# A change to a kernel

A Trainium2 kernel in raw Bass. Each change is traced through the code before it is run; then its result is given, and at the end why.

## The inputs

From the reference program:

~~~python
D_MODEL = 1024
BATCH = 1
SEQ = 512
DEPTH = 1
FOURIER_GROUPS = 4
FOURIER_WIDTH = D_MODEL // 2
FOURIER_GROUP_DIM = FOURIER_WIDTH // FOURIER_GROUPS
MLA_HEADS = 8
QK_NOPE_DIM = 64
QK_ROPE_DIM = 32
V_HEAD_DIM = (D_MODEL // 2) // MLA_HEADS
Q_LORA_RANK = 384
KV_LORA_RANK = 256
Q_BLOCK = 128
ROPE_THETA = 10000.0
D_FF = 2816
NORM_EPS = 1e-6
N_ADA = 9
W_IN_COLS = FOURIER_WIDTH + Q_LORA_RANK + KV_LORA_RANK + QK_ROPE_DIM + 2 * D_MODEL
SPLIT_1 = FOURIER_WIDTH
SPLIT_2 = SPLIT_1 + Q_LORA_RANK
SPLIT_3 = SPLIT_2 + KV_LORA_RANK
SPLIT_4 = SPLIT_3 + QK_ROPE_DIM
HEAD_DIM = 64
NSA_HEADS = 8
NSA_KV = 2
DSA_HEADS = 8
IDX_HEADS = 4
IDX_DIM = 64
CMP_LEN = 32
CMP_STRIDE = 16
CMP_HIDDEN = 2 * HEAD_DIM
SLC_LEN = 64
SLC_TOPN = 16
WIN = 512
DSA_TOPK = 256
D_FF_2 = 4 * D_MODEL
D_MIX = (NSA_HEADS + DSA_HEADS) * HEAD_DIM
EPS = 1e-6
SLC_Q_BLOCK = 16
NEG = -1e30
NSA_COLS = [NSA_HEADS * HEAD_DIM] + [NSA_KV * HEAD_DIM] * 6 + [NSA_HEADS * 3]
D_IN = sum(IN_COLS)
def setup_inputs(seed=0):
    out = dict(first_inputs(seed))
    for name, value in second_inputs(seed + 1).items():
        if name != "x":
            out[name + "_2"] = value
    return out
def setup_inputs(seed=0):
    import zlib
    import numpy as np
    out = dict(_drawn_inputs(seed))
    spreads = {}
    factors = {'ada_b': 4.127,
     'ffn1_norm': 8.0,
     'mix_norm': 8.0,
     'q_norm': 8.0,
     'w_q_up': 8.0,
     'kv_norm': 8.0,
     'w_kv_up': 4.817,
     'w_mla_out': 4.517,
     'ffn2_norm': 8.0,
     'b_ada_2': 3.469,
     'g_pre_mix_2': 4.467,
     'g_post_mix_2': 8.0,
     'g_pre_ffn_2': 8.0,
     'g_post_ffn_2': 8.0,
     'cmp_pe_k_2': 8.0,
     'cmp_pe_v_2': 56.514,
     'cmp_w1_k_2': 3.105,
     'cmp_w2_k_2': 3.165}
    for name, (base, spread) in spreads.items():
        noise = np.random.default_rng([zlib.crc32(name.encode()), seed]).standard_normal(out[name].shape)
        drawn = base * np.exp(spread * noise) if base else spread * noise
        out[name] = __import__('jax').numpy.asarray(drawn.astype(out[name].dtype))
    for name, factor in factors.items():
        out[name] = (out[name] * factor).astype(out[name].dtype)
    return out
~~~

## The kernel

This version passes the check below. Parts that the changes do not touch are left out, as marked.

~~~python
from contextlib import ExitStack
import numpy as np
import concourse.bass as bass
from concourse import mybir
F32 = mybir.dt.float32
F32R = mybir.dt.float32r
I32 = mybir.dt.int32
ALU = mybir.AluOpType
ACT = mybir.ActivationFunctionType
AX = mybir.AxisListType.X
P = 128
D = 1024
T = 512
NC = D // P
NQ = T // P
D_FF = 2816
D_FF_2 = 4096
FOURIER, Q_RANK, KV_RANK, ROPE_1 = 512, 384, 256, 32
MLA_HEADS, NOPE, V_DIM = 8, 64, 64
QK = NOPE + ROPE_1
NSA_HEADS, NSA_KV, HD = 8, 2, 64
IDX_HEADS = 4
CMP_LEN, CMP_STRIDE = 32, 16
# ... lines 24 to 35 left out
I2 = dict(qn=0, kc=512, vc=640, ks=768, vs=896, kw=1024, vw=1152, gl=1280, qd=1304, kd=1816, vd=1880,
          qi=1944, ki=2200, wi=2264)
# ... lines 38 to 63 left out
V_FFN1, V_MIX, V_FFN2, V_FINAL, V_QN, V_KVN, V_ADA1 = 0, 8, 16, 24, 32, 35, 37
V_ADA2, V_PREMIX, V_POSTMIX, V_PREFFN, V_POSTFFN = 128, 176, 184, 192, 200
V_PE = 256
A_FFN1, A_MIX, A_FFN2, A_PREMIX, A_POSTMIX, A_PREFFN, A_POSTFFN, A_G1, A_G3 = range(0, 72, 8)
X_INIT, X_F1A, X_F1B, X_MIX, X_F2A, X_F2B, X_FINAL, X_ATT, X_END = range(0, 72, 8)
def constants():
# ... lines 70 to 80 left out
    for qc in range(NQ):
        n = np.arange(32)[None, :]
        seen = (n * CMP_STRIDE + CMP_LEN - 1 <= qc * P + p) & (n < N_CMP)
# ... lines 84 to 92 left out
    norm = (T * P) ** -0.5
    dft_s = np.stack([np.cos(s) * norm, -np.sin(s) * norm]).astype(np.float32)
# ... lines 95 to 101 stand in the diff
        if at is None:
            at = used[0]
            used[0] += -(-n // 32) * 32
        return nc.alloc_sbuf_tensor_at(name, shape, dt, offset=at)
    def sem(name):
        return ctx.enter_context(nc.semaphore(name))
    raw = place("raw", [P, 2, SLOT])
    w_hi = place("w_hi", [P, 2, SLOT], F32R)
    w_lo = place("w_lo", [P, 2, SLOT], F32R)
# ... lines 111 to 130 stand in the diff
        assert arena + kb * KB <= end, kb
        return int(arena + kb * KB)
    x_nat = place("x_nat", [P, NQ, D], at=at(0))
    vnat = place("vnat", [P, 3, P], at=at(16))
    pe_nat = place("pe_nat", [32, 2, P], at=at(18))
# ... lines 136 to 144 left out
    lat = place("lat", [P, 5, T], at=at(36))
    kr_raw = place("kr_raw", [QK, T], at=at(86))
    sq_sum2 = place("sq_sum2", [P, T], at=at(88))
# ... lines 148 to 171 left out
    o_nat2 = place("o_nat2", [P, NQ, D], at=at(46))
# ... lines 173 to 182 left out
    hid_nat = place("hid_nat", [HD, 2, P], at=at(65.5))
    c8 = place("c8", [P, 4, 8], at=at(67.5))
# ... lines 185 to 195 stand in the diff
    o_nat = place("o_nat", [P, NQ, D], at=at(0))
    pos1 = place("pos1", [P, T], I32, at=at(44))
    pos2 = place("pos2", [P, T], I32, at=at(86.5))
    ps = ctx.enter_context(nc.psum_tensor("ps", [P, 8, 512], F32))
    B_ADA, B_NORM, B_NORM2 = 4, 5, 6
    id_in, row_summed, row_ready = sem("id_in"), sem("row_summed"), sem("row_ready")
    c_in = sem("c_in")
    start_in = [sem(f"start_in{q}") for q in range(ADA_START)]
    raw_in = [sem("raw_in0"), sem("raw_in1")]
    hi_done = sem("hi_done")
    split_done = sem("split_done")
    tile_used = sem("tile_used")
    x_in = [sem(f"x_in{j}") for j in range(4)]
    kst_in, vec_in, pos_in, w2_in = sem("kst_in"), sem("vec_in"), sem("pos_in"), sem("w2_in")
    set_up = sem("set_up")
    x_tr, vec_tr, vec_ready, c_ready = sem("x_tr"), sem("vec_tr"), sem("vec_ready"), sem("c_ready")
    ada_in = [sem("ada_in0"), sem("ada_in1")]
# ... lines 213 to 220 stand in the diff
    f3 = {s: sem(f"ffn3_{s}") for s in ("relu", "sq", "hid")}
    win_mm, win_hi, win_free = sem("win_mm"), sem("win_hi"), sem("win_free")
    ang, sin_done = sem("ang"), sem("sin_done")
    rp_mm, rp_raw, rp_rot, rp_out = sem("rp_mm"), sem("rp_raw"), sem("rp_rot"), sem("rp_out")
    kv_mm, kv_ev, kr_copied = sem("kv_mm"), sem("kv_ev"), sem("kr_copied")
    at_s, at_nm, at_exp, at_tr, at_ev, at_pv, at_o, at_sum, at_pt = (sem(f"at_{s}") for s in ("s", "nm", "exp", "tr", "ev", "pv", "o", "sum", "pt"))
    o_hi_done, o_lo_done = sem("o_hi_done"), sem("o_lo_done")
    gate_mm, gate_done, yb_mm, yb_read, yb_sum, yb_hi, yb_lo = (
        sem(s) for s in ("gate_mm", "gate_done", "yb_mm", "yb_read", "yb_sum", "yb_hi", "yb_lo"))
    wo_mm = sem("wo_mm")
    nat_mm, nat_sig, nat_ev = sem("nat_mm"), sem("nat_sig"), sem("nat_ev")
    ix_mm, ix_relu, ix_acc = sem("ix_mm"), sem("ix_relu"), sem("ix_acc")
    vc_ev, blk_t, blk_hi_done, blk_lo_done = sem("vc_ev"), sem("blk_t"), sem("blk_hi_done"), sem("blk_lo_done")
    cm_o, cm_o_ev = sem("cmp_o"), sem("cmp_o_ev")
    cm_hid, cm_hid_ev, blk_clear = sem("cm_hid"), sem("cm_hid_ev"), sem("blk_clear")
    cm_gelu, cm_kv, cm_kv_ev = sem("cm_gelu"), sem("cm_kv"), sem("cm_kv_ev")
    cm_s, cm_sub, cm_exp, cm_p, cm_tr, cm_ev = (sem(f"cmp_{s}") for s in ("s", "sub", "exp", "p", "tr", "ev"))
    out_tr, out_ev, out_done = sem("out_tr"), sem("out_ev"), sem("out_done")
# ... lines 239 to 248 stand in the diff
    def w2d(w):
        return w.rearrange("o (k p) m -> p (o k) m", p=P)
    def tile_plan():
        t = {}
        w_in, w_in2 = w2d(a["w_in"]), w2d(a["w_in_2"])
        def whole(src):
            return [(src, 0, src.shape[2], 0)], src.shape[1], src.shape[2]
        for j, (c0, n) in enumerate(((IN_Q, 256), (IN_Q + 256, 256), (IN_KV + P, P + ROPE_1), (0, 256), (256, 256))):
# ... lines 257 to 269 left out
        def parts(*names):
            loads, c = [], 0
            for name, n in names:
                first = I2[name] if isinstance(name, str) else I2[name[0]] + name[1]
# ... lines 274 to 286 left out
        for j, name in enumerate(("cmp_w1_k_2", "cmp_w1_v_2")):
            src = a[name].rearrange("o (l d) j -> d (o l) j", d=HD)
# ... lines 289 to 309 left out
    def signal(ins, s, i, per, tiles=1):
        ins.then_inc(tile_used, tiles) if i % per == per - 1 else ins.then_inc(s, 1)
# ... lines 312 to 324 left out
    def _(sp):
# ... lines 326 to 345 left out
        def load_gu(n0, i, w, it0, u, first=False):
            if not first:
                sp.wait_ge(split_done, n0 + 2 * i + u - 1)
            src = w[:, :, bass.ds((i + it0) * 256, 256)]
# ... lines 350 to 399 left out
        for half in range(2):
            n0 = W_FFN3 + 16 * half
            with sp.Fori(0, 4) as it:
                for u in range(2):
                    sp.wait_ge(split_done, it * 2 + (n0 + u - 1))
                    src = up_w[:, :, bass.ds(it * 512 + (2048 * half + 256 * u), 256)]
# ... lines 406 to 415 left out
    def _(pool):
        def split(n, kc, cols, i=0, per=0, first=False, rows=P):
            size = kc * cols
            src, hi, lo = (t[0:rows, n % 2, 0:size] for t in (raw, w_hi, w_lo))
# ... lines 420 to 453 left out
    def mla_units():
        return [dict(q=(lambda h, qc: q_all[:, h, P * qc:P * qc + P]), k=(lambda h, n: k_all[:, h, 0:n]), h=h,
                     width=lambda qc: T, mask=None, gate=None, scale=QK ** -0.5,
                     v=(lambda h, c: v_all[:, c, P * (h // 2):P * (h // 2) + P]), at=V_DIM * (h % 2), col=V_DIM * h,
                     added=0, last=True) for h in range(MLA_HEADS)]
# ... lines 459 to 466 left out
    def block2_units():
        units = []
        for h in range(NSA_HEADS):
            g = h // (NSA_HEADS // NSA_KV)
            for b, k in enumerate((ks, kw)):
                units.append(dict(
# ... lines 473 to 477 left out
                    added=2 * h + b + 1, last=b == 1))
# ... lines 479 to 487 left out
    B_S, B_T, B_O, B_PAIR = (0, 1, 2), (3, 5), (6, 7), 4
# ... lines 489 to 498 left out
    def _(pe):
# ... lines 500 to 509 left out
        def pair_of_groups(banks, n, h_ready, first_done=None):
            wh, wl = slot(w_hi, n, NC, 256), slot(w_lo, n, NC, 256)
            for k in range(NC):
                pe.wait_ge(h_lo_done, h_ready + k + 1)
                for m in range(2):
                    c = slice(P * m, P * m + P)
                    last = mm3(ps[:, banks[m]], wh[:, k, c], wl[:, k, c], h_hi[:, k], h_lo[:, k], k == 0, k == NC - 1)
# ... lines 517 to 533 stand in the diff
                c = 2 * s + half
                o = ps[:, B_ADA, c:c + 1] if per == 0 else ps[:, B_ADA, bass.ds(i * (2 * per) + c, 1)]
                last = pe.matmul(o, ada_sum[:, s % 2, P * half:P * half + P], ones[:, 0:1], start=True, stop=True)
            last.then_inc(ada_mm, 1)
        pe.wait_ge(id_in, 16)
        for m in range(NC):
            if m % 2 == 0:
                pe.wait_ge(x_in[m // 2], 16)
            if m >= 4:
                pe.wait_ge(x_ready, X_INIT + m - 3)
            for c in range(NQ):
# ... lines 545 to 554 stand in the diff
            if pair == 0:
                pe.wait_ge(c_ready, 1)
            else:
# ... lines 558 to 562 left out
        def start_columns(pair):
            if pair:
                pe.wait_ge(mod_read, pair)
            for q, ready in ((0, row_ready), (1, ada_summed)):
                pe.wait_ge(ready, pair + 1)
                rows = slice(0, (1, P)[q])
                for half in range(2):
                    c = 2 * START_STEPS[2 * pair + q] + half
                    last = pe.matmul(ps[:, B_ADA, c:c + 1], ada_sum[rows, q, P * half:P * half + P], ones[rows, 0:1],
                                     start=True, stop=True)
                last.then_inc(ada_mm, 1)
        def first_gates(pair):
            wh, wl = slot(w_hi, 0, NC, 256), slot(w_lo, 0, NC, 256)
            pe.wait_ge(split_done, 1)
            for k in (2 * pair, 2 * pair + 1):
                pe.wait_ge(h_lo_done, k + 1)
                for m in range(2):
                    c = slice(P * m, P * m + P)
                    last = mm3(ps[:, m], wh[:, k, c], wl[:, k, c], h_hi[:, k], h_lo[:, k], k == 0, k == NC - 1)
            return last
        for pair in range(4):
# ... lines 584 to 589 stand in the diff
            if pair:
                first_gates(pair - 1)
# ... lines 592 to 605 left out
        def run_ffn(i):
            f = ffn[i]
            halves = ffn_tiles(i)[0]
            for half, (n0, it0, iters) in enumerate(halves):
# ... lines 610 to 612 left out
                first = i == 0 and half == 0
# ... lines 614 to 619 left out
                with pe.Fori(0, 2) as jj:
# ... lines 621 to 630 left out
                    if i == 0:
                        pe.wait_ge(mod_read, 5)
                        for u in range(2):
# ... lines 634 to 639 stand in the diff
            return group(ps[0:m, g % 4], n, kc, cols, c0, m, xh, xl)
        g = 0
        for j, outs in enumerate((((0, P), (P, P)), ((0, P), (P, P)), ((0, P), (64, QK)), ((0, P), (P, P)), ((0, P), (P, P)))):
# ... lines 643 to 647 left out
                continue
            for c0, m in outs:
# ... lines 650 to 658 stand in the diff
        for gr in range(4):
            for sp2 in range(2):
# ... lines 661 to 668 left out
        for j in range(2):
            pe.wait_ge(split_done, W_DFT_S + j + 1)
            th, tl = slot(w_hi, W_DFT_S + j, 4, T), slot(w_lo, W_DFT_S + j, 4, T)
            for gr in range(4):
                if j == 0:
                    pe.wait_ge(win_free, 15 + gr)
                for c in range(NQ):
                    lo = (a_lo_0, a_lo_1)[c // 2][:, c % 2, gr, P * j:P * j + P]
                    last = mm3(ps[:, (g + gr) % 4], a_hi[:, c, gr, P * j:P * j + P], lo, th[:, c], tl[:, c],
                               j == 0 and c == 0, j == 1 and c == NQ - 1)
                if j == 1:
# ... lines 680 to 685 stand in the diff
            pe.wait_ge(split_done, n + 1)
            wh, wl = slot(w_hi, n, 4, 512), slot(w_lo, n, 4, 512)
            for first in (0, 2):
                pe.wait_ge(win_free, g - 2)
                for k in range(4):
                    if j == 0 and first == 0 and k >= 2:
                        pe.wait_ge(win_free, 19 + k)
                    for m in (first, first + 1):
                        c = slice(P * m, P * m + P)
                        last = mm3(ps[:, (g + m - first) % 4], wh[:, k, c], wl[:, k, c], u_hi[:, k], u_lo[:, k], k == 0, k == 3)
# ... lines 696 to 700 left out
        def rot(r, lhs, rows, src):
# ... lines 702 to 704 left out
            pe.matmul(ps[0:rows, 2 + r % 2], lhs, src[0:rows, r % 2], start=True, stop=True).then_inc(rp_rot, 1)
# ... lines 706 to 719 left out
        pe.wait_ge(l_std, 2)
# ... lines 721 to 733 left out
        def attention(att):
# ... lines 735 to 763 left out
            def turn_pair(u):
# ... lines 765 to 768 left out
                if x["added"]:
                    pe.wait_ge(at_sum, x["added"])
# ... lines 771 to 816 left out
        for i in range(2, 8):
            n = W_OUT + i // 2
            if i % 2 == 0:
                pe.wait_ge(split_done, n + 1)
# ... lines 821 to 829 stand in the diff
        def flush():
            if pend[0] is not None:
# ... lines 832 to 900 left out
        for j in range(2):
            pe.wait_ge(cm_gelu, j + 1)
            pe.transpose(ps[:, (3, 1)[j], 0:HD], hid_nat[:, j], ident[0:HD, 0:HD]).then_inc(cm_hid, 1)
# ... lines 904 to 921 left out
        for qc in range(NQ):
# ... lines 923 to 925 left out
            for gr in range(2):
                last = pe.transpose(ps[:, 3 * (qc % 2), P * gr:P * gr + P], cs[:, qc % 2, P * gr:P * gr + P], ident)
# ... lines 928 to 939 left out
        for i in range(8):
            n = W_OUT2 + i // 2
            if i % 2 == 0:
                next_tile(n)
# ... lines 944 to 951 stand in the diff
                for u in range(2):
                    pe.wait_ge(split_done, it * 2 + (n0 + u + 1))
                    pe.wait_ge(f3["relu"], it * 4 + (16 * half - 2 + 2 * u + START))
# ... lines 955 to 957 left out
            pe.wait_ge(f3["relu"], 16 * half + 16 + START)
            n1 = n0 + 8
            with pe.Fori(0, 2) as jj:
                for jo in range(2):
                    pe.wait_ge(y_ready, jj * 4 + (8 * half + 8 + 2 * jo - 2))
                    for u in range(2):
# ... lines 964 to 966 left out
                        for m in range(2):
                            last = group(ps[:, 2 * jo + m], n, NC, 256, P * m, P, g_hi, g_lo,
# ... lines 969 to 974 stand in the diff
                pe.wait_ge(out_ev, m - 3)
            for c in range(NQ):
                last = pe.transpose(ps[:, m % 4, P * c:P * c + P], xT[:, m, P * c:P * c + P], ident)
            last.then_inc(out_tr, 1)
    def norm_squares(act, i, ready, first, src):
        for m in range(NC):
            act.wait_ge(ready, first + m + 1)
            if m >= 2:
                act.wait_ge(n_acc, added(i, m - 2))
            elif i:
                act.wait_ge(n_acc, last_added(i - 1))
            act.activation(sq[:, m % 2], src[:, m], ACT.Square).then_inc(n_sq, 1)
# ... lines 987 to 994 stand in the diff
            act.activation(h_hi[:, m], tt[:, m % 2], ACT.Identity, bias=mod[:, shift + m:shift + m + 1]).then_inc(h_hi_done, 1)
    @block.scalar
    def _(act):
        def rows(v, lo, n, r, c=0):
            src = v.rearrange("o (m p) -> (o m) p", p=P) if len(v.shape) == 2 else v.rearrange("(m p) -> m p", p=P)
            act.dma_start(vnat[r:r + n, c, :], src[lo:lo + n]).then_inc(vec_in, 16)
        for j, name in enumerate(("c", "c_2")):
            act.dma_start(cT[:, j, :], a[name].rearrange("o (p j) -> p (o j)", j=NC)).then_inc(c_in, 16)
        for name, n, r in (("ffn1_norm", 8, V_FFN1), ("mix_norm", 8, V_MIX), ("ffn2_norm", 8, V_FFN2),
                           ("final_norm", 8, V_FINAL), ("q_norm", 3, V_QN), ("kv_norm", 2, V_KVN), ("ada_b", 72, V_ADA1)):
# ... lines 1005 to 1008 left out
        for j, name in enumerate(("cmp_pe_k_2", "cmp_pe_v_2")):
            for u in range(2):
                act.dma_start(pe_nat[:, j, HD * u:HD * u + HD], a[name].rearrange("o l d -> (o l) d")).then_inc(vec_in, 16)
# ... lines 1012 to 1023 left out
        def run_ffn(i):
            f = ffn[i]
            for half, (n0, it0, iters) in enumerate(ffn_tiles(i)[0]):
# ... lines 1027 to 1031 left out
            norm_squares(act, (1, 3)[i], x_ready, (X_F1B, X_F2B)[i], xT)
        run_ffn(0)
        norm_root(act, 1)
# ... lines 1035 to 1041 stand in the diff
            act.copy(u_hi[:, j], ps[:, (6 + j) % 4]).then_inc(win_hi, 1)
        for j in range(8):
            g = 10 + j
# ... lines 1045 to 1054 stand in the diff
        act.wait_ge(l_t, 5)
        act.dma_start(pos1[:], a["positions"].broadcast_to([P, T])).then_inc(pos_in, 16)
        for j in range(4):
# ... lines 1058 to 1060 left out
        def sines(tab, src):
            b = src
            act.wait_ge(ang, 2 * b + 1)
            act.activation(tab[:, 0], tt[:, 0], ACT.Sin, scale=0.5).then_inc(sin_done, 1)
            act.wait_ge(ang, 2 * b + 2)
            act.activation(tab[:, 1], tt[:, 1], ACT.Sin, scale=-0.5, bias=eps[:, 1:2]).then_inc(sin_done, 1)
# ... lines 1067 to 1082 left out
        def attention(att, oh):
            units, t0, u0, p, small = (att[k] for k in ("units", "t0", "u0", "p", "small"))
            steps = 4 * len(units)
            def exps(t):
# ... lines 1087 to 1091 left out
                src = ps[:, B_S[t % 3], 0:w] if x["mask"] is None else p[:, t % 3, 0:w]
# ... lines 1093 to 1120 left out
        for i in range(8):
            act.wait_ge(yb_sum, i + 1)
            act.copy(h_hi[:, i], tt[:, i % 2]).then_inc(yb_hi, 1)
# ... lines 1124 to 1151 left out
        act.copy(vc[:, 0:T], ps[:, 6]).then_inc(vc_ev, 1)
# ... lines 1153 to 1167 left out
        for qc in range(NQ):
            act.wait_ge(cm_sub, qc + 1)
            act.activation(cs[:, qc % 2], cs[:, qc % 2], ACT.Exp, scale=HD ** -0.5).then_inc(cm_exp, 1)
# ... lines 1171 to 1183 left out
        for half in range(2):
            n0 = W_FFN3 + 16 * half
            with act.Fori(0, 4) as it:
                for j in range(4):
                    u, m = j // 2, j % 2
                    act.wait_ge(tile_used, it * 2 + (n0 + u + 1))
                    act.wait_ge(f3["sq"], it * 4 + (16 * half + START))
                    act.activation(sg3[:, j], ps[:, j], ACT.Relu).then_inc(f3["relu"], 1)
# ... lines 1192 to 1197 left out
    def _(dve):
        count = [0]
        def step(ins):
            count[0] = count[0] + 1
            ins.then_inc(dve_step, 1)
            dve.wait_ge(dve_step, count[0])
        def column(t, c):
            return t[:, c:c + 1]
        step(dve.memset(eps[:, 0:1], EPS))
        step(dve.memset(eps[:, 1:2], float(np.pi / 2)))
        dve.memset(ones[:], 1.0).then_inc(set_up, 1)
        for k, s in enumerate([f[name] for f in ffn for name in ("silu", "hid")] + [f3[name] for name in ("relu", "sq", "hid")]):
            dve.memset(free[:, k:k + 1], 0.0).then_inc(s, START)
        def norm_add(i, m):
            dve.wait_ge(n_sq, 8 * i + m + 1)
            if m == 0:
                if i:
                    dve.wait_ge(n_sum, i)
                    dve.wait_ge(n_acc, last_added(i - 1))
                dve.tensor_copy(sq_sum[:], sq[:, 0]).then_inc(n_acc, 1)
            else:
                dve.wait_ge(n_acc, added(i, m - 1))
# ... lines 1220 to 1239 stand in the diff
                    dve.wait_ge(h_hi_done, 8 * i + k + 1)
                    dve.wait_ge(h_t, 8 * i + k + 1)
                    dve.scalar_tensor_tensor(h_lo[:, k], tt[:, k % 2], column(mod, shift + k), h_hi[:, k].bitcast(F32),
                                             ALU.add, ALU.subtract).then_inc(h_lo_done, 1)
        def weighted_sum(dst, w, c):
            step(dve.tensor_scalar(dst, w[:, 0], cT[:, c, 0:1], None, ALU.mult))
            for j in range(1, NC):
                ins = dve.scalar_tensor_tensor(dst, w[:, j], cT[:, c, j:j + 1], dst, ALU.mult, ALU.add)
                if j < NC - 1:
                    step(ins)
            ins.then_inc(ada_summed, 1)
# ... lines 1251 to 1255 left out
        def copy_x(m):
            dve.wait_ge(x_tr, m + 1)
            dve.tensor_copy(xT[:, m], ps[:, m % 4]).then_inc(x_ready, 1)
# ... lines 1259 to 1265 stand in the diff
            dve.wait_ge(ada_mm, steps_done)
            dve.tensor_tensor(mod[:, lo:hi], ps[:, B_ADA, lo:hi], vec[:, bias:bias + hi - lo], ALU.add).then_inc(mod_read, 1)
# ... lines 1268 to 1270 left out
        def gained(dst, scale_at, gain):
            step(dve.scalar_tensor_tensor(fac[:, dst:dst + 8], mod[:, scale_at:scale_at + 8], 1.0, vec[:, gain:gain + 8],
                                          ALU.add, ALU.mult))
# ... lines 1274 to 1292 left out
        def add_product(bank, m, factor):
            dve.scalar_tensor_tensor(xT[:, m], ps[:, bank], column(fac, factor + m), xT[:, m],
                                     ALU.mult, ALU.add).then_inc(x_ready, 1)
# ... lines 1296 to 1340 left out
        for j in range(5):
            wait_product(dve, win_mm, j, 2, W_MIX)
            dve.tensor_copy(lat[:, j], ps[:, j % 4]).then_inc(win_free, 1)
        wait_product(dve, win_mm, 5, 2, W_MIX)
        dve.tensor_copy(kr_raw[:], ps[0:QK, 1]).then_inc(win_free, 1)
        for j in range(5):
            dve.wait_ge(l_sq, j + 1)
            s = sq_sum if j < 3 else sq_sum2
            if j in (0, 3):
                dve.wait_ge(n_sum, 2)
                dve.tensor_copy(s[:], sq[:, j % 2]).then_inc(l_acc, 1)
            else:
                dve.wait_ge(l_acc, j)
                dve.tensor_tensor(s[:], s[:], sq[:, j % 2], ALU.add).then_inc(l_acc, 1)
# ... lines 1355 to 1357 left out
        for j in range(8):
            g = 10 + j
            dve.wait_ge(win_hi, 4 + j + 1)
# ... lines 1361 to 1376 stand in the diff
                dve.wait_ge(l_t, k + 1)
                dve.tensor_tensor(ln_lo[:, k], tt[:, k % 2], ln_hi[:, k].bitcast(F32), ALU.subtract).then_inc(l_lo_done, 1)
# ... lines 1379 to 1381 left out
        def angles(b, pos, tab):
            freq = column(kst, K_FREQ + b)
# ... lines 1384 to 1386 left out
            step(dve.tensor_copy(tt[:, 0], pos))
            step(dve.tensor_scalar(tt[:, 0], tt[:, 0], freq, None, ALU.mult))
            magic = 1.5 * 2.0 ** 23
            step(dve.tensor_scalar(tt[:, 1], tt[:, 0], float(1 / (2 * np.pi)), magic, ALU.mult, ALU.add))
            step(dve.tensor_scalar(tt[:, 1], tt[:, 1], -magic, None, ALU.add))
# ... lines 1392 to 1396 left out
            dve.tensor_scalar(tt[:, 0], tt[:, 0], 1.0, None, ALU.mult).then_inc(ang, 1)
            dve.wait_ge(ang, 2 * b + 1)
            dve.scalar_tensor_tensor(tt[:, 1], tt[:, 0], -1.0, tt[:, 0], ALU.mult, ALU.max).then_inc(ang, 1)
# ... lines 1400 to 1408 left out
        def rotate(r, rows, src, tab, dst):
# ... lines 1410 to 1414 left out
            dve.tensor_tensor(dst, tt[0:rows, 0], tt[0:rows, 1], ALU.add).then_inc(rp_out, 1)
# ... lines 1416 to 1421 left out
        def attention(att, oh, ol, between=None):
            units, t0, u0, p, small = (att[k] for k in ("units", "t0", "u0", "p", "small"))
            steps = 4 * len(units)
            def maxima(t):
# ... lines 1426 to 1437 left out
                dve.tensor_scalar(small[:, 8 + t % 8:9 + t % 8], mx, -x["scale"], None, ALU.mult).then_inc(at_nm, 1)
            def normalised(u):
# ... lines 1440 to 1445 left out
                src = ps[:, B_O[u % 2]].rearrange("p (q d) -> p q d", q=NQ)[:, :, x["at"]:x["at"] + HD]
                rs_all = rs.unsqueeze(2).broadcast_to([P, NQ, HD])
                dst = att["o"][:, :, x["col"]:x["col"] + HD]
                if not x["added"]:
                    dve.tensor_tensor(dst, src, rs_all, ALU.mult).then_inc(at_o, 1)
                else:
                    new = tt[:, 0, 0:NQ * HD].rearrange("p (q d) -> p q d", q=NQ)
                    if x["added"] > 1:
                        dve.wait_ge(at_sum, x["added"] - 1)
                    dve.tensor_tensor(new, src, rs_all, ALU.mult).then_inc(at_o, 1)
                    dve.wait_ge(at_o, u0 + u + 1)
                    dve.tensor_tensor(dst, dst, new, ALU.add).then_inc(at_sum, 1)
# ... lines 1458 to 1478 left out
        for m in range(NC + 1):
            if m < NC:
                wait_product(dve, yb_mm, m, 4, W_MLA)
                dve.wait_ge(gate_done, 16)
                dve.tensor_tensor(gate[:, m], ps[:, m % 4], gate[:, 8 + m], ALU.mult).then_inc(yb_read, 1)
# ... lines 1484 to 1486 left out
                dve.tensor_tensor(tt[:, m % 2], gate[:, m], ya[:, m], ALU.add).then_inc(yb_sum, 1)
            if m >= 1:
# ... lines 1489 to 1491 left out
                dve.tensor_tensor(h_lo[:, k], tt[:, k % 2], h_hi[:, k].bitcast(F32), ALU.subtract).then_inc(yb_lo, 1)
        def mix_out(m):
            wait_product(dve, wo_mm, m, 2, W_OUT)
            dve.scalar_tensor_tensor(xT[:, m], ps[:, m % 4], column(mod, 40 + m), xT[:, m],
                                     ALU.mult, ALU.add).then_inc(x_ready, 1)
# ... lines 1497 to 1502 left out
        gained(A_PREFFN, 72 + 32, V_PREFFN)
        for dst, g, v in ((A_POSTMIX, 72 + 16, V_POSTMIX), (A_POSTFFN, 72 + 40, V_POSTFFN)):
# ... lines 1505 to 1511 stand in the diff
        modulated(3, A_PREMIX, 72)
        dve.wait_ge(h_lo_done, 32)
        angles(1, pos2[:], tab2)
        def rotate2(i, dst):
            rotate(9 + i, P, rp_raw2, tab2, dst)
        rotate2(0, qi[:, 0])
        rotate2(1, qi[:, 1])
        rotate2(2, kd[:])
        rotate2(3, ki[:])
        for t in (kc, vc):
            step(dve.memset(t[:, T:T + CMP_STRIDE], 0.0))
# ... lines 1523 to 1527 left out
        for c in range(NQ):
# ... lines 1529 to 1532 left out
            dve.tensor_scalar(wsc[:, c, :], ps[:, b, 344:348], IDX_HEADS ** -0.5 * 64 ** -0.5, None, ALU.mult).then_inc(nat_ev, 1)
        dve.wait_ge(nat_ev, NQ)
        for j in range(12):
# ... lines 1536 to 1539 left out
            if h == 0:
                dve.tensor_scalar(s, relu[:, j % 2, 0:w], wsc[:, qc, 0:1], None, ALU.mult).then_inc(ix_acc, 1)
            else:
                dve.wait_ge(ix_acc, j)
                dve.scalar_tensor_tensor(s, relu[:, j % 2, 0:w], wsc[:, qc, h:h + 1], s, ALU.mult, ALU.add).then_inc(ix_acc, 1)
# ... lines 1545 to 1569 left out
        def blocks(j):
            src = (kc, vc)[j]
# ... lines 1572 to 1601 left out
        dve.tensor_copy(hid_v[:, :, :, 0:N_CMP], ps[:, 1, 0:HD].rearrange("p (g n) -> p g n", n=32)[:, :, 0:N_CMP]
                        .unsqueeze(2).broadcast_to([P, NSA_KV, 4, N_CMP])).then_inc(cm_hid_ev, 1)
# ... lines 1604 to 1615 left out
        def cmp_scores(qc):
# ... lines 1617 to 1620 left out
            for gr in range(2):
                mask = kst[:, K_CADD + 32 * qc:K_CADD + 32 * qc + 32].unsqueeze(1).broadcast_to([P, 4, 32])
                ins = dve.tensor_tensor(s[:, 4 * gr:4 * gr + 4], heads(ps[:, 5 - qc % 2 + 2 * gr, 0:128]), mask, ALU.add)
# ... lines 1624 to 1626 left out
        def cmp_probs(qc):
# ... lines 1628 to 1630 left out
            step(dve.reciprocal(c8[:, 1, :], c8[:, 1, :]))
            g = gsig[:, qc, :].rearrange("p (h b) -> p h b", b=3)[:, :, 0]
            step(dve.tensor_tensor(c8[:, 2, :], c8[:, 1, :], g, ALU.mult))
            step(dve.tensor_tensor(s, s, mask8(K_CMUL, qc), ALU.mult))
            dve.tensor_tensor(s, s, per_head(2, qc), ALU.mult).then_inc(cm_p, 1)
# ... lines 1636 to 1643 left out
        def out2(m):
            wait_product(dve, wo2_mm, m, 2, W_OUT2)
            dve.tensor_copy(y2[:, m], ps[:, m % 4]).then_inc(y_ready, 1)
        def add_normed(factor, first):
# ... lines 1648 to 1654 stand in the diff
        norm_inverse(5)
        dve.wait_ge(y_ready, 8)
        chunks_then_add(6, add_normed(A_POSTMIX, X_ATT))
        norm_inverse(6)
        modulated(4, A_PREFFN, 72 + 24)
        for half in range(2):
            n0 = W_FFN3 + 16 * half
            start = count[0]
            with dve.Fori(0, 4) as it:
                count[0] = it * 4 + start
                for j in range(4):
                    k = 4 * it + j
                    dve.wait_ge(f3["relu"], it * 4 + (16 * half + j + 1 + START))
                    dve.wait_ge(f3["hid"], it * 4 + (16 * half + j + START))
                    dve.tensor_tensor(tt[:, j % 2], sg3[:, j], sg3[:, j], ALU.mult).then_inc(f3["sq"], 1)
                    dve.wait_ge(f3["sq"], it * 4 + (16 * half + j + 1 + START))
# ... lines 1671 to 1675 left out
            def down(m):
                dve.wait_ge(tile_used, n1 + 2 * (m // 2) + 2)
                if half == 0:
                    dve.tensor_copy(y2[:, m], ps[:, m % 4]).then_inc(y_ready, 1)
                else:
                    dve.tensor_tensor(y2[:, m], y2[:, m], ps[:, m % 4], ALU.add).then_inc(y_ready, 1)
# ... lines 1682 to 1706 left out
~~~

## The check

Each version is built for the chip and then run in the instruction-level simulator with its race detector on. The run must end, and the outputs must be finite and agree with the reference within bounds. A version can fail by a data race, a semaphore race, a deadlock, NaN or inf, wrong values, a read of memory that it has not written, or a refusal by the build. The simulator fills memory that was never written with NaN and refuses most reads of bytes that still belong to an earlier tile. The race detector takes semaphore waits and drains, with what follows from them, as order. Queue order serves between TensorE's matmuls and transposes, except in the row-tile case below; on another engine it does not order a compute instruction's write after an earlier compute instruction's read, whatever the distance. It also counts as data races, when nothing orders them, two engines on one PSUM bank and 32-partition quadrant, reads included; two matmuls from different row tiles of one tiling mode into one bank and quadrant; and two Pool instructions in which different Q7 cores both read or both write the same 16 partitions, the cores being counted from each operand's start partition. A wait on an engine's compute instruction covers its earlier compute instructions. Most reads of SBUF or PSUM bytes last written under another tensor's name are refused, padding included.

## Change 1, to the kernel above

~~~diff
--- before.py
+++ after.py
@@ -95,7 +95,7 @@
     return k, dft_d, dft_s
 def build(nc, a, out):
     ctx = ExitStack()
-    base = -(-nc.sbuf_base // 64) * 64
+    base = -(-nc.sbuf_base // 512) * 512
     used = [base]
     def place(name, shape, dt=F32, at=None):
         n = 4 * int(np.prod(shape[1:]))
@@ -111,20 +111,18 @@
     xT = place("xT", [P, NC, T])
     h_hi = place("h_hi", [P, NC, T], F32R)
     h_lo = place("h_lo", [P, NC, T], F32R)
+    tt = place("tt", [P, 2, T])
+    sq = place("sq", [P, 2, T])
+    root = place("root", [P, 16])
+    sq_sum = place("sq_sum", [P, T])
+    ones = place("ones", [P, P])
     kst = place("kst", [P, K_COLS])
-    ones = place("ones", [P, P])
     vec = place("vec", [P, 320])
     mod = place("mod", [P, 120])
     fac = place("fac", [P, 72])
     cT = place("cT", [P, 2, NC])
-    eps = place("eps", [P, 2])
-    free = place("free", [P, 8])
-    rb = place("rb", [P, T])
-    sq_sum = place("sq_sum", [P, T])
-    std = place("std", [P, T])
-    tt = place("tt", [P, 2, T])
-    sq = place("sq", [P, 2, T])
-    arena = used[0]
+    eps, free = vec[:, 110:112], vec[:, 112:120]
+    arena = -(-used[0] // 512) * 512
     end = nc.sbuf_usable_end
     KB = 1024
     def at(kb):
@@ -185,11 +183,11 @@
     tab2 = place("tab2", [P, 2, T], at=at(68))
     rp_raw2 = place("rp_raw2", [P, 2, T], at=at(72))
     kc = place("kc", [P, T + CMP_STRIDE], at=at(76))
-    vc = place("vc", [P, T + CMP_STRIDE], at=at(78.25))
-    qi = place("qi", [P, 2, T], at=at(80.5))
-    ki = place("ki", [P, T], at=at(84.5))
-    relu = place("relu", [P, 2, T], at=at(86.5))
-    small2 = place("small2", [P, 64], at=at(90.5))
+    vc = place("vc", [P, T + CMP_STRIDE], at=at(78.0625))
+    qi = place("qi", [P, 2, T], at=at(80.125))
+    ki = place("ki", [P, T], at=at(84.125))
+    relu = place("relu", [P, 2, T], at=at(86.125))
+    small2 = place("small2", [P, 64], at=at(90.125))
     y2 = place("y2", [P, NC, T], at=at(64))
     small1 = place("small1", [P, 64], at=at(90))
     sg3 = place("sg3", [P, 4, T], at=at(80))
@@ -213,8 +211,8 @@
     ada_summed, ada_mm, mod_read = sem("ada_summed"), sem("ada_mm"), sem("mod_read")
     dve_step = sem("dve_step")
     x_ready, y_ready = sem("x_ready"), sem("y_ready")
-    n_sq, n_acc, n_sum, n_std, n_rb = (sem(f"norm_{s}") for s in ("sq", "acc", "sum", "std", "rb"))
-    l_sq, l_acc, l_sum, l_std, l_rb = (sem(f"lat_{s}") for s in ("sq", "acc", "sum", "std", "rb"))
+    n_sq, n_acc, n_sum, n_std, n_inv, n_rb = (sem(f"norm_{s}") for s in ("sq", "acc", "sum", "std", "inv", "rb"))
+    l_sq, l_acc, l_sum, l_std, l_inv, l_rb = (sem(f"lat_{s}") for s in ("sq", "acc", "sum", "std", "inv", "rb"))
     h_t, h_hi_done, h_lo_done = sem("h_t"), sem("h_hi_done"), sem("h_lo_done")
     l_t, l_hi_done, l_lo_done = sem("l_t"), sem("l_hi_done"), sem("l_lo_done")
     ffn = [{s: sem(f"ffn{i}_{s}") for s in ("silu", "hid")} for i in (1, 2)]
@@ -239,10 +237,11 @@
     wo2_mm = sem("wo2_mm")
     ident = kst[:, K_ID:K_ID + P]
     DIRECT = (4, 6)
+    ON_DVE = NC - 2
     def added(i, m):
-        return 8 * i + m + 1 - sum(d < i for d in DIRECT)
+        return sum(NC - 1 if k in DIRECT else ON_DVE for k in range(i)) + m + 1
     def last_added(i):
-        return added(i, 6 if i in DIRECT else 7)
+        return added(i, NC - 2 if i in DIRECT else ON_DVE - 1)
     block = ctx.enter_context(nc.Block())
     def start_ada(q):
         return ada_more[:, q - 2] if 2 <= q < 7 else ada[:, q % 2]
@@ -517,17 +516,34 @@
                     if first_done is not None and k == NC - 1 and m == 0:
                         last.then_inc(first_done, 1)
             return last
+        def token_sums(src, col, first, stop):
+            for c in range(NQ):
+                last = pe.matmul(ps[:, B_NORM2, col + c:col + c + 1], src[:, P * c:P * c + P], ones[:, 0:1],
+                                 start=first and c == 0, stop=stop, skip_group_check=True)
+            return last
+        def spread(bank, col):
+            for c in range(NQ):
+                last = pe.matmul(ps[:, bank, P * c:P * c + P], root[:, col + c:col + c + 1].broadcast_to([P, P]), ident,
+                                 start=True, stop=True)
+            return last
         def norm_sum(i):
             if i:
                 pe.wait_ge(n_std, i)
             if i in DIRECT:
                 for m in range(NC):
                     pe.wait_ge(n_sq, 8 * i + m + 1)
-                    last = pe.matmul(ps[:, B_NORM], ones[:], sq[:, m % 2], start=m == 0, stop=m == NC - 1)
+                    last = token_sums(sq[:, m % 2], 0, m == 0, m == NC - 1)
                     last.then_inc(n_acc if m < NC - 1 else n_sum, 1)
-                return
-            pe.wait_ge(n_acc, added(i, 7))
-            pe.matmul(ps[:, B_NORM], ones[:], sq_sum[:], start=True, stop=True).then_inc(n_sum, 1)
+            else:
+                pe.wait_ge(n_acc, last_added(i))
+                token_sums(sq_sum, 0, True, False)
+                for m in range(ON_DVE, NC):
+                    pe.wait_ge(n_sq, 8 * i + m + 1)
+                    last = token_sums(sq[:, m % 2], 0, False, m == NC - 1)
+                last.then_inc(n_sum, 1)
+        def norm_spread(i):
+            pe.wait_ge(n_inv, i + 1)
+            spread(B_NORM, 4).then_inc(n_rb, 1)
         def ada_mm_step(s, i=0, per=0, col=None):
             pe.wait_ge(ada_summed, i * per + (s + 1 - ROWS))
             for half in range(2):
@@ -545,10 +561,10 @@
                 last = pe.transpose(ps[:, m % 4, P * c:P * c + P], x_nat[:, c, P * m:P * m + P], ident)
             last.then_inc(x_tr, 1)
         pe.wait_ge(vec_in, 16 * N_VEC)
-        pe.transpose(ps[:, B_NORM2, 0:109], vnat[0:109, 0, :], ident[0:109, 0:109])
-        pe.transpose(ps[:, B_NORM2, 128:208], vnat[0:80, 1, :], ident[0:80, 0:80])
+        pe.transpose(ps[:, B_NORM, 0:109], vnat[0:109, 0, :], ident[0:109, 0:109])
+        pe.transpose(ps[:, B_NORM, 128:208], vnat[0:80, 1, :], ident[0:80, 0:80])
         for j in range(2):
-            last = pe.transpose(ps[:, B_NORM2, V_PE + 32 * j:V_PE + 32 * j + 32], pe_nat[:, j, :], ident[0:32, 0:32])
+            last = pe.transpose(ps[:, B_NORM, V_PE + 32 * j:V_PE + 32 * j + 32], pe_nat[:, j, :], ident[0:32, 0:32])
         last.then_inc(vec_tr, 1)
         pe.wait_ge(set_up, 1)
         def start_row(pair):
@@ -584,6 +600,7 @@
             if pair == 0:
                 start_row(0)
                 norm_sum(0)
+                norm_spread(0)
             start_columns(pair)
             if pair < 3:
                 start_row(pair + 1)
@@ -634,6 +651,7 @@
                             ada_mm_step(s0 + 2 * iters + u, jj, 2)
         run_ffn(0)
         norm_sum(1)
+        norm_spread(1)
         def win_group(g, n, kc, cols, c0, m, xh, xl):
             if g >= 4:
                 pe.wait_ge(win_free, g - 3)
@@ -650,9 +668,10 @@
                 last = win_group(g, n, NC, plan[n][2], c0, m, h_hi, h_lo)
                 signal(last, win_mm, g, 2)
                 g += 1
-        for i, (b, s) in enumerate(((B_NORM, sq_sum), (B_NORM2, sq_sum2))):
+        for i, s in enumerate((sq_sum, sq_sum2)):
             pe.wait_ge(l_acc, (3, 5)[i])
-            pe.matmul(ps[:, b], ones[:], s[:], start=True, stop=True).then_inc(l_sum, 1)
+            last = token_sums(s, 4 * i, i == 0, True)
+        last.then_inc(l_sum, 1)
         n = W_DFT_D
         pe.wait_ge(split_done, n + 1)
         ch, cl = slot(w_hi, n, 1, 256)[:, 0], slot(w_lo, n, 1, 256)[:, 0]
@@ -680,6 +699,10 @@
                     signal(last, win_mm, gr, 4)
                 elif gr == 3:
                     last.then_inc(tile_used, 1)
+            if j == 0:
+                pe.wait_ge(l_inv, 1)
+                spread(B_NORM, 8)
+                spread(B_NORM2, 12).then_inc(l_rb, 1)
         g += 4
         for j in range(2):
             n = W_FO + j
@@ -821,9 +844,11 @@
             pe.wait_ge(yb_read, 5 + i) if i < 4 else pe.wait_ge(x_ready, X_MIX + i - 3)
             signal(group(ps[:, i % 4], n, NC, 256, P * (i % 2), P, h_hi, h_lo), wo_mm, i, 2)
         norm_sum(2)
+        norm_spread(2)
         run_ffn(1)
-        norm_sum(3)
-        norm_sum(4)
+        for i in (3, 4):
+            norm_sum(i)
+            norm_spread(i)
         R64 = kst[:, K_R64:K_R64 + P]
         pend = [None]
         r = [0]
@@ -944,8 +969,9 @@
             if i >= 4:
                 pe.wait_ge(y_ready, i - 3)
             signal(group(ps[:, i % 4], n, NC, 256, P * (i % 2), P, h_hi, h_lo), wo2_mm, i, 2)
-        norm_sum(5)
-        norm_sum(6)
+        for i in (5, 6):
+            norm_sum(i)
+            norm_spread(i)
         for half in range(2):
             n0 = W_FFN3 + 16 * half
             with pe.Fori(0, 4) as it:
@@ -969,6 +995,7 @@
                                          k0=8 * u, start=u == 0, stop=u == 1)
                         last.then_inc(tile_used, 1)
         norm_sum(7)
+        norm_spread(7)
         for m in range(NC):
             pe.wait_ge(x_ready, X_END + m + 1)
             if m >= 4:
@@ -987,8 +1014,8 @@
     def norm_root(act, i):
         act.wait_ge(n_sum, i + 1)
         if i:
-            act.wait_ge(n_rb, i)
-        act.activation(std[:], ps[:, B_NORM], ACT.Sqrt, scale=1.0 / D, bias=eps[:, 0:1]).then_inc(n_std, 1)
+            act.wait_ge(n_inv, i)
+        act.activation(root[:, 0:4], ps[:, B_NORM2, 0:4], ACT.Sqrt, scale=1.0 / D, bias=eps[:, 0:1]).then_inc(n_std, 1)
     def mod_high(act, i, shift, chunks=range(NC)):
         for m in chunks:
             act.wait_ge(h_t, 8 * i + m + 1)
@@ -1035,7 +1062,7 @@
         mod_high(act, 1, 24)
         for j in range(5):
             act.wait_ge(win_free, j + 1)
-            act.wait_ge(l_acc, j - 1) if j >= 2 else act.wait_ge(n_acc, 16)
+            act.wait_ge(l_acc, j - 1) if j >= 2 else act.wait_ge(n_sum, 2)
             act.activation(sq[:, j % 2], lat[:, j], ACT.Square).then_inc(l_sq, 1)
         for j in range(4):
             wait_product(act, win_mm, 6 + j, 2, W_MIX)
@@ -1045,10 +1072,10 @@
             wait_product(act, win_mm, j, 8, W_DFT_D, before=5)
             act.copy(a_hi[:, 2 * (j % 2):2 * (j % 2) + 2, j // 2, :],
                      ps[:, g % 4].rearrange("p (c m) -> p c m", c=2)).then_inc(win_hi, 1)
-        for i, (b, dst, n) in enumerate(((B_NORM, std, Q_RANK), (B_NORM2, rb, KV_RANK))):
-            act.wait_ge(l_sum, i + 1)
-            act.wait_ge(h_lo_done, 16)
-            act.activation(dst[:], ps[:, b], ACT.Sqrt, scale=1.0 / n, bias=eps[:, 0:1]).then_inc(l_std, 1)
+        act.wait_ge(l_sum, 1)
+        for i, n in enumerate((Q_RANK, KV_RANK)):
+            act.activation(root[:, 8 + 4 * i:12 + 4 * i], ps[:, B_NORM2, 4 * i:4 * i + 4], ACT.Sqrt, scale=1.0 / n,
+                           bias=eps[:, 0:1]).then_inc(l_std, 1)
         for j in range(5):
             act.wait_ge(l_t, j + 1)
             act.copy(ln_hi[:, j], tt[:, j % 2]).then_inc(l_hi_done, 1)
@@ -1220,20 +1247,22 @@
                 dve.tensor_tensor(sq_sum[:], sq_sum[:], sq[:, m % 2], ALU.add).then_inc(n_acc, 1)
         def norm_inverse(i):
             dve.wait_ge(n_std, i + 1)
-            dve.reciprocal(rb[:], std[:]).then_inc(n_rb, 1)
+            if i:
+                dve.wait_ge(n_rb, i)
+            dve.reciprocal(root[:, 4:8], root[:, 0:4]).then_inc(n_inv, 1)
             dve.wait_ge(n_rb, i + 1)
         def chunks_then_add(i, chunk):
             for m in range(NC + 1):
                 if m < NC:
                     chunk(m)
-                if m >= 1 and i not in DIRECT:
+                if 1 <= m <= ON_DVE and i not in DIRECT:
                     norm_add(i, m - 1)
         def modulated(i, factor, shift, chunks=range(NC)):
             for m in [*chunks, None]:
                 if m is not None:
                     if m >= 2:
                         dve.wait_ge(h_lo_done, 8 * i + m - 1)
-                    dve.scalar_tensor_tensor(tt[:, m % 2], xT[:, m], column(fac, factor + m), rb[:],
+                    dve.scalar_tensor_tensor(tt[:, m % 2], xT[:, m], column(fac, factor + m), ps[:, B_NORM],
                                              ALU.mult, ALU.mult).then_inc(h_t, 1)
                 if m != chunks[0]:
                     k = chunks[-1] if m is None else m - 1
@@ -1259,7 +1288,7 @@
         chunks_then_add(0, copy_x)
         dve.wait_ge(vec_tr, 1)
         for lo, hi in ((0, 109), (128, 208), (256, 320)):
-            ins = dve.tensor_copy(vec[:, lo:hi], ps[:, B_NORM2, lo:hi])
+            ins = dve.tensor_copy(vec[:, lo:hi], ps[:, B_NORM, lo:hi])
         ins.then_inc(vec_ready, 1)
         dve.wait_ge(vec_ready, 1)
         def read_mod(lo, hi, bias, steps_done):
@@ -1361,16 +1390,15 @@
             sp2, gr = j % 2, j // 2
             dve.tensor_tensor((a_lo_0, a_lo_1)[sp2][:, :, gr, :], ps[:, g % 4].rearrange("p (c m) -> p c m", c=2),
                               a_hi[:, 2 * sp2:2 * sp2 + 2, gr, :].bitcast(F32), ALU.subtract).then_inc(win_free, 1)
-        for i, dst in enumerate((std, rb)):
-            dve.wait_ge(l_std, i + 1)
-            dve.reciprocal(dst[:], dst[:]).then_inc(l_rb, 1)
-        dve.wait_ge(l_rb, 2)
+        dve.wait_ge(l_std, 2)
+        dve.reciprocal(root[:, 8:16], root[:, 8:16]).then_inc(l_inv, 1)
+        dve.wait_ge(l_rb, 1)
         for j in range(6):
             if j < 5:
                 if j >= 2:
                     dve.wait_ge(l_lo_done, j - 1)
-                dve.scalar_tensor_tensor(tt[:, j % 2], lat[:, j], column(vec, V_QN + j), (std if j < 3 else rb)[:],
-                                         ALU.mult, ALU.mult).then_inc(l_t, 1)
+                dve.scalar_tensor_tensor(tt[:, j % 2], lat[:, j], column(vec, V_QN + j),
+                                         ps[:, B_NORM if j < 3 else B_NORM2], ALU.mult, ALU.mult).then_inc(l_t, 1)
             if j >= 1:
                 k = j - 1
                 dve.wait_ge(l_hi_done, k + 1)
@@ -1505,7 +1533,7 @@
             step(dve.tensor_tensor(fac[:, dst:dst + 8], mod[:, g:g + 8], vec[:, v:v + 8], ALU.mult))
         norm_inverse(3)
         def final_norm(m):
-            dve.scalar_tensor_tensor(xT[:, m], xT[:, m], column(vec, V_FINAL + m), rb[:],
+            dve.scalar_tensor_tensor(xT[:, m], xT[:, m], column(vec, V_FINAL + m), ps[:, B_NORM],
                                      ALU.mult, ALU.mult).then_inc(x_ready, 1)
         chunks_then_add(4, final_norm)
         norm_inverse(4)
@@ -1648,7 +1676,7 @@
             def chunk(m):
                 if m:
                     dve.wait_ge(x_ready, first + m)
-                step(dve.scalar_tensor_tensor(tt[:, m % 2], y2[:, m], column(fac, factor + m), rb[:], ALU.mult, ALU.mult))
+                step(dve.scalar_tensor_tensor(tt[:, m % 2], y2[:, m], column(fac, factor + m), ps[:, B_NORM], ALU.mult, ALU.mult))
                 dve.tensor_tensor(xT[:, m], xT[:, m], tt[:, m % 2], ALU.add).then_inc(x_ready, 1)
             return chunk
         chunks_then_add(5, out2)
~~~

### Trace

1. Hunks in order.
 - `base` and `arena` rounded to 512 bytes. `tt`, `sq`, `root` (new, [P,16]), `sq_sum` and `ones` regrouped; `rb` and `std` dropped; `eps`, `free` become `vec[:, 110:112]` and `vec[:, 112:120]`.
 - `vc`, `qi`, `ki`, `relu`, `small2` packed lower.
 - New semaphores `n_inv`, `l_inv`. `ON_DVE = 6`; `added`/`last_added` recounted.
 - PE: `token_sums` into bank 6 (`B_NORM2`), `spread` into bank 5 (`B_NORM`); `norm_sum` takes chunks 6 and 7 straight from `sq`; `norm_spread` after each `norm_sum`. `vec` transposes move to bank 5.
 - Latent norm: sums in bank 6 columns 0..7, one `l_sum`, spreads into banks 5 and 6 inside the DFT loop.
 - ACT: roots into `root`; waits on `n_inv`, `n_sum`, `l_sum`. DVE: reciprocals on `root`, `ps[:, B_NORM]` in place of `rb`.

2. Space. Gone: `rb` and `std`, 4096 bytes, and the `eps`/`free` slots, 64. Added: `root`, 64, and two roundings below 512 each. The arena starts lower or equal, so space closes.

3. `vec` aliases. Copies into `vec` cover 0:109, 128:208 and 256:320; columns 110..119 are untouched by them. `free` has seven columns used (two FFNs times two, plus three), 112..118. `eps` is written by `step(dve.memset(...))` before any `n_acc`; ACT's first norm use follows `n_sum`, which follows `n_acc`. Closed.

4. Arena offsets. `kc` is 528·4 = 2112 bytes = 2.0625 KB, so 76 → 78.0625; `vc` → 80.125; `qi` → 84.125; `ki` → 86.125; `relu` → 90.125; `small2` → 90.375. No overlap in the chain. `pos2` at 86.5..88.5 lies under `relu`, written only after `angles(1, pos2[:], tab2)` and the rotations. `small2` now shares bytes with `small1` (90..90.25), which belongs to the first attention; norms 2 to 4 order the engines between. Closed on the printed lines.

5. Written bits in `token_sums`. The first matmul, c = 0, has `start=True`: the Trainium skill's PSUM page says this clears the bits of the whole 2 KiB bank over the written quadrants, data kept. Output is 128 partitions by one column, so all four quadrants. Columns 1, 2, 3 find clear bits and overwrite; chunks 6 and 7 find set bits and add. For the latents, `first=i == 0` clears once; columns 4..7 then overwrite on clear bits. Sums are right.

6. `spread`. out[p, j] = Σ_k root[k, col+c]·ident[k, j] = root[j, col+c]: the token's inverse on every partition, columns 128c..128c+127. Each start clears bits only, so the earlier quarters keep their data. The zero-step stationary operand is an element step along the partition; both operands are F32 in SBUF. Legal.

7. `n_acc` counts. Norm 0: DVE gives 6 through `if 1 <= m <= ON_DVE`, norm_add(0..5); `last_added(0)` = 6. Norm 1: 7..12. Norms 2, 3: to 24. Norm 4, direct: PE increments m = 0..6, 25..31. Norm 5: 32..37. Norm 6: 38..44. Norm 7: 45..50. In ACT, m = 7 waits `added(i, 5)`, which frees sq[1] of chunk 5. Consistent; PE and DVE increments alternate by norm, and ACT's m = 0 wait on `last_added(i-1)` separates them.

8. Does ACT overwrite `sq` while PE still reads chunk 6 or 7? After a norm that is not direct, the m = 0 wait covers only DVE's chunk 5 and does not reach those reads. But `norm_root(act, i)` waits `n_sum` ≥ i+1, set by the last PE matmul, and stands on ACT ahead of the next squares, whose input is derived from that norm. The latent squares wait `n_sum` ≥ 2 explicitly. Closed.

9. `sq_sum` reuse: norm_add at m = 0 waits `n_sum` ≥ i. Between norms 1 and 2 the latent sum also reads it on PE; `l_sum` → ACT → `l_std` → DVE waits 2 before going on. Closed.

10. `root`. ACT rewrites 0:4 after `n_inv` ≥ i, DVE's read. DVE rewrites 4:8 after `n_rb` ≥ i, PE's read. PE reads 4:8 after `n_inv` ≥ i+1. Columns 8..15 are used once: ACT, then `l_std` 2, DVE in place, then `l_inv` 1, PE. The removed `h_lo_done` wait protected `std`/`rb`, which are gone.

11. Bank 6 between norms: `norm_sum(i)` waits `n_std` ≥ i, ACT's read. After attention, DVE reads of `B_O` precede its `n_acc` increments. Bank 5: `norm_spread(i)` waits a reciprocal issued after all DVE reads of the old spread, and a wait on a compute instruction covers earlier compute instructions of that engine. While `final_norm` reads bank 5, `norm_sum(4)` writes bank 6; likewise norms 5 and 6. FFN3 uses banks 0..3 during `modulated(4, ...)`. Closed.

12. Start. `vec` transposes are in bank 5; DVE copies them before `norm_inverse(0)`, and `norm_spread(0)` waits for it. Does `norm_spread(0)` before `start_columns(0)` lock? It would if DVE read `ada_mm` before `norm_inverse(0)`; those DVE lines and the row's bank are left out, so this stays open.

13. Latent spread. PE after j = 0 waits `l_inv`. DVE reaches it after eight `a_lo` subtractions, needing only products PE issued earlier; PE's `win_free` 15..18 in that pass needs those same subtractions. ACT's roots need `l_sum`, already issued. No cycle. Before spreading into bank 6, `l_inv` follows `l_std` 2, ACT's reads.

14. Does a later PE write hit bank 5 or 6 while DVE reads the latent spreads? The kept wait `l_std, 2` no longer covers those reads. The DVE loop issues `l_t` 5 before `l_lo_done` 4, so any matmul that consumed ln chunk 3 comes after all bank 5 and 6 reads; `l_lo_done` 3 comes after the bank 5 reads. Products on ln data that wait for it are safe; the banks and waits there are left out.

15. DVE operands: `xT`, `lat` or `y2` in SBUF with one PSUM tensor, so the one-PSUM-input limit holds. F32 sums over 1024 values and a multiply by identity keep precision.

16. Weighing. No fault appears in printed lines. Riskiest new access is the long DVE read of bank 5, closed by `pe.wait_ge(n_inv, i + 1)` for the next spread; the residual risks are a hidden cycle at norm 0 and a bank clash in left-out projections. The forecast is a pass.

Verdict before the run: it passes the check (chance of passing: 77 in 100).

### Result

The version passed the check. It also gave the right result on a Trainium2 chip.

## Why change 1 passed

A near version failed with a data race:

~~~text
PsumBankConflict: PSUM bank conflict (core 0): PE WRITE(ps) and the earlier DVE READ(ps) both use PSUM bank 6, partitions 0-31, and nothing orders them: the earlier instruction is DVE instruction #27 and engine PE is only synchronized with DVE instructions through #23.
Prior Instruction I-9912 : DVE TensorCopy out=[dt.float32@vec_61_set+256:[[320, 128], [1, 64]]] in=[dt.float32@ps_set+3328:[[4096, 128], [1, 64]]]  update:S[vec_ready]++1
[cut]
~~~

From that version to this one:

~~~diff
--- before.py
+++ after.py
@@ -562,8 +562,8 @@
             last.then_inc(x_tr, 1)
         pe.wait_ge(vec_in, 16 * N_VEC)
-        pe.transpose(ps[:, B_NORM2, 0:109], vnat[0:109, 0, :], ident[0:109, 0:109])
-        pe.transpose(ps[:, B_NORM2, 128:208], vnat[0:80, 1, :], ident[0:80, 0:80])
+        pe.transpose(ps[:, B_NORM, 0:109], vnat[0:109, 0, :], ident[0:109, 0:109])
+        pe.transpose(ps[:, B_NORM, 128:208], vnat[0:80, 1, :], ident[0:80, 0:80])
         for j in range(2):
-            last = pe.transpose(ps[:, B_NORM2, V_PE + 32 * j:V_PE + 32 * j + 32], pe_nat[:, j, :], ident[0:32, 0:32])
+            last = pe.transpose(ps[:, B_NORM, V_PE + 32 * j:V_PE + 32 * j + 32], pe_nat[:, j, :], ident[0:32, 0:32])
         last.then_inc(vec_tr, 1)
         pe.wait_ge(set_up, 1)
@@ -1289,5 +1289,5 @@
         dve.wait_ge(vec_tr, 1)
         for lo, hi in ((0, 109), (128, 208), (256, 320)):
-            ins = dve.tensor_copy(vec[:, lo:hi], ps[:, B_NORM2, lo:hi])
+            ins = dve.tensor_copy(vec[:, lo:hi], ps[:, B_NORM, lo:hi])
         ins.then_inc(vec_ready, 1)
         dve.wait_ge(vec_ready, 1)
~~~

The easiest place to break is PSUM bank 6 at the start. `token_sums` now writes the token sums of norm 0 to `ps[:, B_NORM2, ...]`, and in the near version the `vec` transposes also went to that bank, from which DVE copies them out.

The message shows the pair: a PE write in bank 6 and the DVE TensorCopy of the third slice, 64 columns from 256, that raises `vec_ready`. PE was synchronized with DVE only through #23, the copy was #27. `norm_sum(0)` waits on `n_acc`, which DVE raises in `chunks_then_add(0, copy_x)` before the copies, and on `n_sq`, which ACT raises for squares of the chunks that the same loop copies; so neither wait covers the copies into `vec`. Counted back from #27 over the three copies and `copy_x(7)`, #23 is `norm_add(0, 5)`, which raises the last `n_acc` that `norm_sum(0)` awaits; so the PE write is a `token_sums` matmul, though its line is cut.

The passing version moves transposes and copies to `B_NORM`, bank 5. The first later PE write printed there is `spread(B_NORM, 4)` in `norm_spread(0)`, behind `pe.wait_ge(n_inv, i + 1)`. `norm_inverse` raises `n_inv` on DVE, and it reads a root that needs the sums; its call for norm 0 is left out, but it cannot stand before `chunks_then_add(0, copy_x)`, whose `n_acc` those sums need, and no line is left out between that loop and the copies, so the copies precede it on DVE. The rule is the checker's, stated in the check and the message: two engines on one bank and quadrant need an order. The Trainium skill's PSUM page says such an overlap raises an error on the chip.

The trace in hindsight. The forecast was right. Step 12 decided it: "DVE copies them before `norm_inverse(0)`, and `norm_spread(0)` waits for it" is the order that the near version lacked in bank 6. It rested partly on a left-out line, the call of `norm_inverse(0)`, and left a lock at norm 0 open; the run ended, which settles that, and the bank clash left open in step 14 was not reported. Step 11 treats bank 6 only between norms and never names the start there.

Step 4 holds: `small2`, before at 90.5, now stands at 90.125..90.375 and shares 90.125..90.25 with `small1`, which spans 90..90.25. The recounts of step 7, 6, 12, 24, 31, 37, 44 and 50, hold.

To carry over. When a reduction moves to another PSUM bank, list the other engine's last reads of that bank and check that the writer's semaphore wait is raised after them, not by earlier instructions of that engine.
